# A change to a kernel

A Trainium2 kernel in raw Bass. Each change is traced through the code before it is run; then its result is given, and at the end why.

## The inputs

From the reference program:

~~~python
D_MODEL = 1024
BATCH = 1
SEQ = 256
DEPTH = 2
ROPE_THETA = 500000.0
EPS = 1e-6
NEG = -1e30
Q_BLOCK = 128
GROUP_WIDTH = D_MODEL // 4
D_MIX = 4 * GROUP_WIDTH
MLA_HEADS = 4
MLA_NOPE = 64
MLA_ROPE = 32
MLA_QK = MLA_NOPE + MLA_ROPE
MLA_V = GROUP_WIDTH // MLA_HEADS
MLA_Q_RANK = 256
MLA_KV_RANK = 128
CONV_WIDTH = 3
SG_CHUNK = 128
SG_GROUPS = 4
SG_GDIM = GROUP_WIDTH // SG_GROUPS
MOBA_HEADS = 4
MOBA_HD = GROUP_WIDTH // MOBA_HEADS
MOBA_ROT = MOBA_HD // 4
MOBA_BLOCK = 256
MOBA_TOPK = 3
SPLIT_SIZES = (
    MLA_Q_RANK, MLA_KV_RANK, MLA_ROPE, GROUP_WIDTH,
    GROUP_WIDTH, GROUP_WIDTH, GROUP_WIDTH, GROUP_WIDTH,
    GROUP_WIDTH, GROUP_WIDTH, GROUP_WIDTH,
    GROUP_WIDTH, GROUP_WIDTH, GROUP_WIDTH, GROUP_WIDTH,
)
D_IN = 3488
GRID_W = 64
N_HEADS = 16
HEAD_DIM = D_MODEL // N_HEADS
NA_ROWS = 8
NA_COLS = 16
NA_QCOLS = NA_COLS
NA_KCOLS = 2 * NA_COLS
GQA_KV_HEADS = 4
GQA_GROUP = N_HEADS // GQA_KV_HEADS
ROPE_THETA_2 = 10000.0
N_GROUPS = 4
TOP_K = 2
def setup_inputs(seed=0):
    out = dict(first_inputs(seed))
    for name, value in second_inputs(seed + 1).items():
        if name != "x":
            out[name + "_2"] = value
    return out
def setup_inputs(seed=0):
    import zlib
    import numpy as np
    out = dict(_drawn_inputs(seed))
    spreads = {}
    factors = {'mla_q_norm_g': 5.778,
     'mla_kv_norm_g': 4.991,
     'mla_q_g': 7.83,
     'mla_k_nope_g': 6.844,
     'mla_k_rope_g': 8.0,
     'sg_ln_g': 3.03,
     'sg_ln_b': 4.871,
     'moba_q_g': 7.915,
     'moba_k_g': 8.0,
     'ada_b_2': 4.471,
     'na_rpb_2': 7.134,
     'gqa_q_norm_2': 31.033,
     'gqa_k_norm_2': 29.135,
     'moe_b_group_2': 4.688,
     'moe_b_expert_2': 8.0}
    for name, (base, spread) in spreads.items():
        noise = np.random.default_rng([zlib.crc32(name.encode()), seed]).standard_normal(out[name].shape)
        drawn = base * np.exp(spread * noise) if base else spread * noise
        out[name] = __import__('jax').numpy.asarray(drawn.astype(out[name].dtype))
    for name, factor in factors.items():
        out[name] = (out[name] * factor).astype(out[name].dtype)
    return out
~~~

## The kernel

This version passes the check below. Parts that the changes do not touch are left out, as marked.

~~~python
import itertools
from contextlib import ExitStack
import numpy as np
import concourse.bass as bass
from concourse import mybir
F32 = mybir.dt.float32
I32 = mybir.dt.int32
ALU = mybir.AluOpType
ACT = mybir.ActivationFunctionType
AX = mybir.AxisListType.X
P = 128
NT = 2
D = 1024
NC = 8
DEPTH = 2
# ... lines 16 to 25 left out
CQ, CKV, KR, GA, CH, CB, CC, GB, SU, SV, GC, MQ, MK, MV, GD = (
# ... lines 27 to 30 left out
    0, 128, 256, 384, 512, 640, 896, 920, 928, 992, 1056, 1184, 1312, 1344)
# ... lines 32 to 65 stand in the diff
    0, 6976, 9024, 11072, 13120, 15168, 17216, 19264, 21312, 22912, 23680, 24192, 24896)
# ... lines 67 to 69 left out
        self.e, self.sem, self.n, self.past, self.last = e, sem, 0, {}, None
    def wait_ge(self, sem, value):
        if self.past.get(sem.name, 0) < value:
            self.past[sem.name] = value
            self.e.wait_ge(sem, value)
    def step(self, ins):
        ins.then_inc(self.sem, 1)
        self.n += 1
        self.last = (self.sem, self.n)
        return self.last
    def tell(self, ins, sem, value):
        ins.then_inc(sem, 1)
        self.last = (sem, value)
        return self.last
    def chain(self):
        if self.last:
            self.wait_ge(*self.last)
def bcast(a, ax, n):
    u = a.unsqueeze(ax)
    sh = list(u.shape)
    sh[ax] = n
    return u.to_broadcast(sh)
def kxn(w, j0, n):
    return w[:, j0:j0 + n].rearrange("(p c) n -> p c n", p=P)
def program(nc, A, out):
    with ExitStack() as ctx:
        def sb(name, shape, dt=F32):
            return ctx.enter_context(nc.sbuf_tensor(name, shape, dt))
        sems = {}
        def sem(name):
            if name not in sems:
                sems[name] = ctx.enter_context(nc.semaphore("s_" + name))
            return sems[name]
# ... lines 103 to 110 left out
        ccol = sb("ccol", [P, 8])
        abc = sb("abc", [P, DEPTH, 48])
# ... lines 113 to 122 stand in the diff
        posi = sb("posi", [P, NT], I32)
        posf = sb("posf", [P, NT])
# ... lines 125 to 127 left out
        ones = sb("ones", [P, 128])
# ... lines 129 to 134 left out
        def view(o, *dims):
            n = 1
            for d in dims:
                n *= d
            v = AR[:, o:o + n]
            if len(dims) == 2:
                v = v.rearrange("p (a b) -> p a b", a=dims[0])
            if len(dims) == 3:
                v = v.rearrange("p (a b c) -> p a b c", a=dims[0], b=dims[1])
            return v
        BIG = view(A_BIG, NT, D_IN)
        XN = view(A_XN, NT, D)
        HT = view(A_HT, NC, 256)
        YT = view(A_YT, NC, 256)
# ... lines 149 to 158 left out
        sgw = view(A_SGW, 4, 128)
# ... lines 160 to 166 stand in the diff
        QF = SSF[:, 1280:2048].rearrange("p (t n) -> p t n", t=NT)
        KV = YT[:, 0:4, :].rearrange("p a n -> p (a n)").rearrange("p (t n) -> p t n", t=NT)
# ... lines 169 to 197 left out
        GT = [[view(6144 + 256 * w + 128 * f, NT * 2 * 2, 16).rearrange("p (t a o) d -> p t a o d", t=NT, a=2)
# ... lines 199 to 215 left out
        G2 = [mpart[:, 512 * j:512 * j + 512] for j in range(2)]
# ... lines 217 to 228 left out
        def filled(*name):
            b, n = RESULT[name]
            return sem(f"filled{b}"), n
        def drained(*name):
            b, n = RESULT[name]
            return sem(f"drained{b}"), n
        def bank(*name):
            return banks[RESULT[name][0]]
        PIECE, BEFORE, DONE = {}, {}, {}
# ... lines 238 to 240 left out
        def plan():
# ... lines 242 to 251 left out
            for l in range(DEPTH):
                for f in LOADS[l]:
                    if f == "ada":
                        put(("ada", next(n_ada)), RING)
                    else:
# ... lines 257 to 263 stand in the diff
                if i:
# ... lines 265 to 271 stand in the diff
                    for j in range(4):
# ... lines 273 to 277 left out
        def loaded(*name):
            s, n = PIECE[name]
# ... lines 280 to 287 stand in the diff
                g = []
# ... lines 289 to 324 left out
        def gates2(i, n):
            return drained("g2", i, n)
        block = ctx.enter_context(nc.Block())
        @block.tensor
        def _(eng):
            pe = Engine(eng, sem("pe"))
            def begin(b, *name):
                if n_results[b]:
                    pe.wait_ge(sem(f"drained{b}"), n_results[b])
                n_results[b] += 1
                RESULT[name] = b, n_results[b]
                return banks[b]
            def end(ins, *name):
                ins.then_inc(filled(*name)[0], 1)
# ... lines 339 to 341 left out
            def product(o, pairs):
                for i, (l, r) in enumerate(pairs):
                    ins = eng.matmul(o, l, r, start=i == 0, stop=i == len(pairs) - 1)
                return ins
# ... lines 346 to 357 left out
            n_tot = itertools.count()
            def next_bank():
# ... lines 360 to 370 stand in the diff
                pe.wait_ge(sem("lpart"), i + 1)
                end(product(o[:, 0:72], [(ones[:, :], LPART)]), "lsum", i)
            def first_layer(l):
                def chunk(seg, t, b, j0, n):
                    o = begin(b, "in", l, seg, t)
                    pe.wait_ge(*loaded("in", l, seg))
# ... lines 377 to 381 left out
                def section(seg, k, b):
                    o = begin(b, "in", l, seg, k)
                    pe.wait_ge(*loaded("in", l, seg))
# ... lines 385 to 393 left out
                def spatial():
                    o = begin(next_bank(), "spat", l)
                    pe.wait_ge(sem("ones"), 1)
# ... lines 397 to 409 left out
                def deviations():
                    o = begin(2, "rsb", l)
                    pe.wait_ge(sem("ones"), 1)
                    pe.wait_ge(sem("rsd"), l + 1)
                    end(product(o[:, 0:256], [(ones[:, :], diag[:, 0:256])]), "rsb", l)
                todo = list(FILL[l])
# ... lines 416 to 422 stand in the diff
                            chunk("qk", int(f[-1]), next_bank(), MQ, 512)
                        elif f[:-1] in SEG:
# ... lines 425 to 437 left out
                pe.wait_ge(sem("cq"), l + 1)
# ... lines 439 to 492 left out
                for j in range(2):
# ... lines 494 to 501 stand in the diff
                                         drained("o", ("mix", l), 2 * t))[m])
                            for x in range(2):
                                ins = eng.matmul(o[:, :], BIG[:, x, OUTS[m] + 128 * t:OUTS[m] + 128 * t + 128],
# ... lines 505 to 511 stand in the diff
                for i in range(n + 2):
# ... lines 513 to 535 left out
                    if i >= 2:
# ... lines 537 to 541 left out
                        for x in range(2):
                            for kt in range(nkt):
                                for b in range(2):
                                    ins = eng.matmul(o[64 * b:64 * b + 64, 128 * x:128 * x + 128], g["v"][2 * x + b][kt],
# ... lines 546 to 557 stand in the diff
                for h in range(2):
                    o = begin(2 * t + h, "nT", n, t, h)
# ... lines 560 to 565 left out
            def raw_cols(i, t):
                xv = X[:, t, :].rearrange("p (k c) -> p c k", c=NC)
                pe.wait_ge(sem("raw"), 2 * i + t + 1)
                for h in range(2):
                    o = begin(h, "nT", 2 * i, t, h)
                    for a in range(4):
# ... lines 572 to 593 stand in the diff
                for f in ("o10", "o11"):
                    common(i, f)
                logits(i, 0)
# ... lines 597 to 606 stand in the diff
                    kind, a = f[0], [int(x) for x in f[1:]]
                    if kind in "kq":
                        name = "qkv", 0, a[0] // 4 + (2 if kind == "k" else 0)
                        w = piece(name, NC, 512)
                        pe.wait_ge(*loaded(*name))
                        c0 = 128 * (a[0] % 4)
                        ins = product(o[:, :], [(w[:, c, c0:c0 + 128], HT[:, c, :]) for c in range(NC)])
                    elif kind == "p":
# ... lines 615 to 617 left out
                        pe.wait_ge(*loaded(*name))
                        for x in range(2):
                            c0 = 128 * (b % 4 + x)
                            ins = product(o[:, 128 * x:128 * x + 128],
                                          [(w[:, c, c0:c0 + 128], HT[:, c, 128 * t:128 * t + 128]) for c in range(NC)])
                    else:
# ... lines 624 to 626 left out
                        pe.wait_ge(*loaded(*name))
                        c0 = 256 * (r % 2)
# ... lines 629 to 637 left out
                todo = list(NA_ROUNDS)
# ... lines 639 to 645 stand in the diff
                            common(0, f)
# ... lines 647 to 657 left out
            def grouped():
                def unit(f):
                    o = begin(next_bank(), "gqa", f)
                    kind, a = f[0], [int(x) for x in f[1:]]
                    if kind in "kq":
# ... lines 663 to 665 left out
                        pe.wait_ge(*loaded(*name))
# ... lines 667 to 673 left out
                    else:
                        j, t = a
                        pe.wait_ge(sem("roped"), ROPED.index(f"q{j}{t}") - 1)
                        for c in range(4):
# ... lines 678 to 700 stand in the diff
                        else:
# ... lines 702 to 707 left out
                fill_bank[0] = [7, 2, 3]
# ... lines 709 to 727 stand in the diff
                pe.wait_ge(sem("asg"), i + 1)
# ... lines 729 to 732 left out
            def experts(i):
# ... lines 734 to 744 left out
                for q in range(NQ):
# ... lines 746 to 750 left out
                    for j in range(4):
                        o = begin(2 + j % 2, "gu", i, q, j)
                        for m in range(2):
                            name = "gu", i, 4 * q + j, m
                            w = piece(name, NC, 512)
                            pe.wait_ge(*loaded(*name))
# ... lines 757 to 771 left out
                    o = begin(4, "gsT", i, q)
                    pe.wait_ge(sem("gs"), 8 * i + q + 1)
# ... lines 774 to 781 stand in the diff
                    def down(n):
                        o = begin(5 + n, "dn", i, q, n)
                        for j in range(4):
                            pe.wait_ge(*drained("aT", i, q, j))
                        for f in range(4):
                            for j in range(4):
# ... lines 788 to 793 left out
                                pe.wait_ge(*loaded(*name))
# ... lines 795 to 869 left out
        def _(eng):
            v = Engine(eng, sem("v"))
            def tt(o, a, b, op):
                return eng.tensor_tensor(o, a, b, op)
# ... lines 874 to 877 left out
            def stt(o, a, s, b, op0, op1):
                return eng.scalar_tensor_tensor(out=o, in0=a, scalar=s, in1=b, op0=op0, op1=op1)
            def red(o, a, op):
                return eng.tensor_reduce(o, a, AX, op)
            def free(ins, *name):
                return v.tell(ins, *drained(*name))
# ... lines 884 to 912 left out
            def ada(steps):
# ... lines 914 to 926 stand in the diff
                    ins = stt(acc, w, ccol[:, c:c + 1], acc, ALU.mult, ALU.add)
                    if c < NC - 1:
                        v.step(ins)
# ... lines 930 to 955 stand in the diff
# ... lines 956 to 996 left out
                def gated_conv():
                    v.wait_ge(sem("gate"), 4 * l + 4)
# ... lines 999 to 1005 stand in the diff
# ... lines 1006 to 1008 left out
                def gated_spatial():
                    v.wait_ge(*filled("spat", l))
# ... lines 1011 to 1016 left out
                def spatial_variance():
# ... lines 1018 to 1023 left out
                    v.tell(ts(st[:, 60:62], ba[:, :, 1], EPS, ALU.add), sem("svar"), l + 1)
                def spatial_norm():
                    v.wait_ge(sem("srs"), l + 1)
                    v.chain()
                    for t in range(NT):
                        ins = ts(svv[:, t, :], svv[:, t, :], ba[:, t, 0:1], ALU.subtract, st2[:, 24 + t:25 + t], ALU.mult)
                        if t:
                            v.tell(ins, sem("svn"), l + 1)
# ... lines 1032 to 1046 left out
                v.tell(ts(st[:, 32:34], st[:, 32:34], 1.0 / D, ALU.mult, EPS, ALU.add), sem("xvar"), l + 1)
# ... lines 1048 to 1052 left out
                v.wait_ge(*filled("in", l, "cq", 1))
# ... lines 1054 to 1065 left out
                v.tell(tt(sect(CKV, 128), sect(CKV, 128), rn(1, 128), ALU.mult), sem("cq"), l + 1)
# ... lines 1067 to 1096 left out
                v.wait_ge(*drained("in", l, "cq", 0))
# ... lines 1098 to 1140 left out
                for j in range(2):
                    for t in range(NT):
                        xx = X[:, t, 512 * j:512 * j + 512]
# ... lines 1144 to 1153 stand in the diff
                def gated(j):
# ... lines 1155 to 1157 left out
                    v.wait_ge(sem("gate"), 4 * tag[1] + g["kind"])
# ... lines 1159 to 1219 left out
            def norm_columns(n, i, k):
# ... lines 1221 to 1224 left out
                v.step(tt(COMB[:, n, 1], LNC[:, 1, n], sc, ALU.mult))
# ... lines 1226 to 1232 stand in the diff
                    v.chain()
                    ins = red(LPART[:, 36 * w:36 * w + 36], LTMP.rearrange("p c n -> p n c"), ALU.add)
# ... lines 1235 to 1250 left out
            def logits(i, t):
# ... lines 1252 to 1254 left out
                free(stt(tmp, lsum[:, 0, :], bn_a[:, t, 0:1], bank("rt", i, t)[:, 0:36], ALU.mult, ALU.add), "rt", i, t)
                v.chain()
# ... lines 1257 to 1263 stand in the diff
                v.chain()
                ins = stt(X[:, t, o], X[:, t, o], ALPHA, TMP[:, 0:256], ALU.mult, ALU.add)
# ... lines 1266 to 1272 left out
            def side(i, tokens, more):
                for f in tokens:
                    kind = f[0]
                    if kind == "+":
# ... lines 1277 to 1282 stand in the diff
                        router_sums(i)
# ... lines 1284 to 1302 left out
            def neighbourhood():
                for b in (1, 3):
                    v.wait_ge(*filled("mT", 0, b))
                    for ci in range(2):
# ... lines 1307 to 1309 left out
                        if ci:
# ... lines 1311 to 1325 stand in the diff
                            tb = cst[:, k + 32 * t:k + 32 * t + 32].rearrange("p (a d) -> p a d", a=2)
# ... lines 1327 to 1339 left out
                def rotate(f):
# ... lines 1341 to 1346 left out
                    c1, c2, s1, s2 = [bcast(GT[int(f[0] == "k")][w][:, t, :, o, :], 1, nh) for w in range(2) for o in range(2)]
# ... lines 1348 to 1359 left out
                    v.tell(eng.tensor_copy(KDUP[:, t], bcast(x, 2, 2)), sem("kdup"), t + 1)
                def more(f):
                    if f[0] == "v":
# ... lines 1363 to 1369 stand in the diff
                todo = list(GQA_SIDE)
# ... lines 1371 to 1380 left out
            def router(i):
# ... lines 1382 to 1413 left out
                v.tell(tt(eg, lg, bcast(mg, 2, 4), ALU.subtract), sem("eg"), i + 1)
# ... lines 1415 to 1446 left out
            def experts(i, chosen):
# ... lines 1448 to 1463 left out
                for q in range(NQ):
# ... lines 1465 to 1470 left out
                    for j in range(4):
# ... lines 1472 to 1487 left out
                        for t in range(NT):
                            ins = tt(GS[u][:, t, :].rearrange("p (e s) -> p e s", e=4), SEL[u][t],
                                     bcast(gates[:, t, 4 * q:4 * q + 4], 2, CAP), ALU.mult)
                            if t:
                                v.tell(ins, sem("gs"), 8 * i + q + 1)
                            else:
# ... lines 1494 to 1502 stand in the diff
                    if q + 1 < NQ:
# ... lines 1504 to 1533 left out
                    def end():
                        for n in range(2):
                            down(n)
                            combine(n)
# ... lines 1538 to 1606 left out
        def _(eng):
            s = Engine(eng, sem("a"))
            def act(o, a, f, **kw):
                return eng.activation(o, a, f, **kw)
            def free(ins, *name):
                return s.tell(ins, *drained(*name))
# ... lines 1613 to 1622 left out
            def first_layer(l):
# ... lines 1624 to 1692 left out
                for t in range(NT):
                    s.wait_ge(*drained("in", l, "qk", t))
# ... lines 1695 to 1747 left out
            def outputs(tag, j):
                t, g = divmod(j, 4)
                s.wait_ge(*filled("o", tag, j))
# ... lines 1751 to 1757 stand in the diff
# ... lines 1758 to 1774 left out
            def normed(i, t):
                s.wait_ge(*filled("pT", TAG[i], 7, 1))
# ... lines 1777 to 1796 stand in the diff
# ... lines 1797 to 1803 left out
                def take(f):
                    o = bank("na", f)[:, 0:256]
                    kind, a = f[0], [int(x) for x in f[1:]]
# ... lines 1807 to 1821 left out
# ... lines 1822 to 1836 stand in the diff
# ... lines 1837 to 1853 left out
# ... lines 1854 to 1868 stand in the diff
# ... lines 1869 to 1871 left out
            def experts(i):
# ... lines 1873 to 1886 left out
                for q in range(NQ):
                    for j in range(4):
# ... lines 1889 to 1892 left out
# ... lines 1893 to 1900 stand in the diff
                o_pe, o_v, o_s = sem(f"o_pe{i}"), sem(f"o_v{i}"), sem(f"o_s{i}")
                own = Engine(eng, o_s)
# ... lines 1903 to 1928 left out
        def _(eng):
            g = Engine(eng, sem("g"))
            def tt(o, a, b, op):
                return eng.tensor_tensor(o, a, b, op)
# ... lines 1933 to 1935 left out
            def small(dst, src, name):
                eng.dma_start(dst, src).then_inc(sem(name), 16)
# ... lines 1938 to 1947 left out
            def norm_before(i):
                g.wait_ge(*drained("o", TAG[i], 7))
# ... lines 1950 to 1972 left out
            def first_layer(l):
# ... lines 1974 to 1989 left out
                g.wait_ge(sem("svar"), l + 1)
                rsqrt(st2[:, 24:26], st[:, 60:62], "srs", l + 1)
                svv = sect(SV, 256)
                g.wait_ge(sem("svn"), l + 1)
# ... lines 1994 to 1997 left out
            g.tell(eng.memset(ones[:, :], 1.0), sem("ones"), 1)
# ... lines 1999 to 2003 left out
            g.wait_ge(*loaded("in", 0, "cq"))
# ... lines 2005 to 2012 stand in the diff
            small(qkn[:, :], A["gqa_qk_norm"].unsqueeze(0).to_broadcast([P, 128]), "in2")
# ... lines 2014 to 2045 left out
        def _(eng):
            sp = Engine(eng, sem("sp"))
            def load(dst, src, *name):
                held = BEFORE[name]
                s, _ = PIECE[name]
                if held in PARTS:
                    parts, first = PARTS[held]
                    h = dst.shape[1] // parts
                    for k in range(parts):
                        if k < parts - 1:
                            sp.wait_ge(sem("parts"), first + k)
                        else:
                            sp.wait_ge(*DONE[held])
                        eng.dma_start(dst[:, h * k:h * k + h, :], src[:, h * k:h * k + h, :]).then_inc(sem(f"slot{s}"), 16)
                    return
                if held:
                    sp.wait_ge(*DONE[held])
# ... lines 2063 to 2088 left out
            def ada(n):
                i, j = divmod(n, 12)
                rect(A["ada_w"][i], 512 * j, 512, "ada", n)
# ... lines 2092 to 2233 left out
~~~

## The check

Each version is built for the chip and then run in the instruction-level simulator with its race detector on. The run must end, and the outputs must be finite and agree with the reference within bounds. A version can fail by a data race, a semaphore race, a deadlock, NaN or inf, wrong values, a read of memory that it has not written, or a refusal by the build. The simulator fills memory that was never written with NaN and refuses most reads of bytes that still belong to an earlier tile.

## Change 1, to the kernel above

~~~diff
--- before.py
+++ after.py
@@ -32,34 +32,31 @@
 RING = 5
 EXTRA = 4
 ORDER = (0, 2, 1, 3)
+ADA_IN = 4
 NE = 32
 NQ = NE // 4
 CAP = 32
 SEG = {"qk": MQ, "v": MV, "a": GA, "b": CB, "g": GB, "s": SV}
 PLAIN = (("v", 0), ("s", 0))
-FILL = tuple((("qk0",), ("qk1",) + one, ("v0",), ("v1", "tot"), ("s0",), ("s1", "Sd"), ("a0",), ("a1", "Sc", "Sa"),
-              ("b1", "tot"), ("b0",), ("g1", "tot"), ("g0",), ("spat", "tot", "Sb")) for one in ((), ("tot",)))
-MIX_SIDE = tuple(((), one, (), ("ext", "v1"), (), (), ("s1", "svar", "ada", "bd"), ("a0", "svn", "ada"),
-                  ("a1", "ada"), ("b1", "z", "ext", "ada"), ("b0", "conv", "ada"), ("g1", "su", "ext", "ada"), ("g0",),
+FILL = tuple((("qk0",), ("qk1",) + one, ("v0",), ("v1",), ("s0",), ("s1", "Sd"), ("a0",), ("a1", "Sc", "Sa"),
+              ("b1", "tot"), ("b0",), ("g1",), ("g0",), ("spat", "tot", "Sb")) for one in ((), ("tot",)))
+MIX_SIDE = tuple(((), one, (), ("v1",), (), (), ("s1", "svar", "ada", "bd"), ("a0", "svn", "ada"),
+                  ("a1", "ada"), ("b1", "z", "ext", "ada"), ("b0", "conv", "ada"), ("g1", "su", "ada"), ("g0",),
                   ("spat", "gb")) for one in ((), ("ext",)))
 OUTS = (GA, GB, GC, GD)
-LOADS = (("cq", "qk", "v", "ada", "s", "a", "ada", "b", "ada", "g", "ada", 0, "ada", 1, "ada"),
-         ("cq", "ada", "qk", "v", "ada", "s", "a", "ada", "b", "ada", "g", "ada", 0, "ada", 1, "ada"))
+LOADS = (("cq", "qk", "v", "ada", "s", "a", "ada", "b", "ada", "g", "ada", 0, "ada", 1, "ada", "ada"),
+         ("cq", "ada", "qk", "v", "ada", "s", "a", "ada", "b", "ada", "g", "ada", 0, "ada", 1, "ada", "ada"))
 NA_FIRST = ("k0", "k1", "q0", "q1")
-NA_ROUNDS = (("t13", "k2", "k3", "q2", "q3"), ("t14", "v00", "v10", "k4", "k5", "p04"),
-             ("t15", "v01", "v11", "k6", "k7", "p06"), ("t16", "v02", "v12"), ("t17", "v03", "v13"),
-             ("p14", "g0", "g1", "g2", "g3"), ("p16", "l", "o00"), ("o01",), ("o02",), ("o03",))
-NA_SIDE = ((), ("x13", "+", "+"), ("x14", "+", "+"), ("x15", "+", "+"), ("x16", "+", "+"), ("x17", "+", "+"),
-           ("m", "+", "+"), ("l", "o00"), ("o01",), ("o02", "o03", "s"))
-NA_LOADS = ((2, 378), (0, 378), ("ada", 13, 355), (3, 426), (4, 408), ("ada", 14, 374), (1, 466), ("ada", 15, 393),
-            (5, 448), ("ada", 16, 409), ("ada", 17, 426), ("ada", 18, 439), ("ada", 19, 452),
-            ("wo", 0, 498), ("wo", 1, 505))
-GQA_ROUNDS = (("q01",), ("r10",), ("q11",), ("r01",), ("t21",), ("r11",),
-              ("o00",), ("l", "o01"), ("o02", "t22"), ("o03",))
-GQA_SIDE = (("x20", "v10"), ("w10",), ("v01", "+", "w01"), ("+",), ("v11", "+", "w11"), ("+",), ("x21", "n", "+"), ("m", "+", "o00"),
-            ("l", "o01"), ("o02", "x22", "o03", "s"))
-GQA_LOADS = ((2, 14), (0, 39), (1, 52), ("ada", 20, 8), ("ada", 21, 53), ("wo", 0, 115), ("wo", 1, 123), ("ada", 22, 70),
-             ("ada", 23, 85))
+NA_ROUNDS = (("t7", "k2", "k3", "q2", "q3"), ("t8", "v00", "v10", "k4", "k5", "p04"), ("v01", "v11", "k6", "k7", "p06"),
+             ("t9", "v02", "v12"), ("v03", "v13"), ("t10", "p14", "g"), ("p16", "l", "o00"), ("t11", "o01"), ("o02",), ("o03",))
+NA_SIDE = (("+",), ("x7", "+", "+"), ("x8", "+", "+"), ("+", "+"), ("x9", "+", "+"), ("+", "+"), ("m", "x10", "+"),
+           ("l", "d", "o00"), ("x11", "o01"), ("o02", "o03", "s"))
+NA_LOADS = ((2, 355), (0, 355), ("ada", 15, 335), (3, 400), (4, 385), ("ada", 16, 341), ("ada", 17, 353), (1, 440),
+            ("ada", 18, 365), (5, 425), ("ada", 19, 377), ("ada", 20, 389), ("ada", 21, 402), ("ada", 22, 414), ("wo", 0, 470),
+            ("wo", 1, 477), ("ada", 23, 428))
+GQA_ROUNDS = (("q01",), ("r10",), ("q11",), ("r01",), (), ("r11",), ("o00",), ("l", "o01"), ("o02",), ("o03",))
+GQA_SIDE = (("v10",), ("w10",), ("v01", "w01"), ("d",), ("v11", "w11"), (), ("n",), ("m", "o00"), ("l", "o01"), ("o02", "o03", "s"))
+GQA_LOADS = ((2, 14), (0, 39), (1, 52), ("wo", 0, 105), ("wo", 1, 113))
 ROPED = ("k0", "k1", "q00", "q10", "q01", "q11")
 TAG = ("na", "gqa")
 A_BIG, A_XN, A_HT, A_YT, A_WA, A_SS, A_EE, A_ET, A_ROWS, A_UQ, A_UKV, A_SGW, A_END = (
@@ -113,10 +110,9 @@
         mod = sb("mod", [P, DEPTH, 48])
         mpart = sb("mpart", [P, 1024])
         diag = sb("diag", [P, 512])
-        dsum = sb("dsum", [P, 8])
         lsum = sb("lsum", [P, 2, 36])
         cw = sb("cw", [P, DEPTH, 6])
-        grow = sb("grow", [P, D])
+        mpart2 = sb("mpart2", [P, 1024])
         wr = sb("wr", [P, DEPTH, 8, 36])
         br = sb("br", [P, DEPTH, 36])
         qkn = sb("qkn", [P, 128])
@@ -160,7 +156,8 @@
         JUNK = view(A_EE, D)
         GB_ = view(A_ROWS, D)
         TMP = view(A_ROWS + 1024, 512)
-        PART = [mpart[:, 0:512], mpart[:, 512:1024], view(A_ROWS + 1536, 512), view(A_ROWS + 2048, 512)]
+        PART = [mpart, mpart2]
+        GROW = view(A_ROWS + 1536, 512)
         ident = cst[:, K_ID:K_ID + 128]
         cqT = XN[:, 0, 0:512].rearrange("p (c n) -> p c n", c=2)
         ckT = XN[:, 0, 512:768]
@@ -257,7 +254,7 @@
                         put(("out", l, f) if f in (0, 1) else ("in", l, f), RING)
             for *f, when in NA_LOADS:
                 put(("wo", 0, f[1]) if f[0] == "wo" else ("ada", f[1]) if f[0] == "ada" else ("qkv", 0, *f), RING, when)
-            for k, when in enumerate((486, 487, 510, 505)):
+            for k, when in enumerate((460, 461, 482, 477)):
                 age[RING + k] = when
             now[0] = 1000
             for i in range(DEPTH):
@@ -265,7 +262,7 @@
                     base = now[0]
                     for *f, when in GQA_LOADS:
                         put(("ada", f[1]) if f[0] == "ada" else ("wo", 1, f[1]) if f[0] == "wo" else ("qkv", 1, *f), RING, base + when)
-                    for k, when in enumerate((95, 96, 128, 122)):
+                    for k, when in enumerate((85, 86, 118, 112)):
                         age[RING + k] = base + when
                     now[0] = base + 200
                 for q in range(NQ):
@@ -280,8 +277,8 @@
             return sem(f"slot{s}"), 16 * n
         def piece(name, c, n):
             return slots[PIECE[name][0]][:, 0:c * n].rearrange("p (c n) -> p c n", c=c)
-        def part(n):
-            return PART[n % 2 if n < 13 else (n - 11) % 4]
+        def gate_diagonal(n):
+            return diag if n == 2 else GROW
         def softmax_groups():
             out = {}
             for l in range(DEPTH):
@@ -360,11 +357,21 @@
                 b = fill_bank[0].pop(0)
                 fill_bank[0].append(b)
                 return b
-            def total(n, b):
-                o = begin(b, "adaT", n)
+            def total(m):
+                o = begin(next_bank(), "adaT", m)
                 pe.wait_ge(sem("ones"), 1)
-                pe.wait_ge(sem("ada"), n + 1)
-                end(product(o[:, :], [(ones[:, :], part(n))]), "adaT", n)
+                pe.wait_ge(sem("ada"), 2 * m + 2)
+                a = PART[m % 2][:, :].rearrange("p (k c) -> p c k", c=NC)
+                for c in range(NC):
+                    ins = eng.matmul(o[:, c:c + 1], a[:, c, :], ones[:, 0:1], start=True, stop=True)
+                end(ins, "adaT", m)
+            def gate_rows(n, to, *name):
+                o = [begin(to[h], *name, h) for h in range(2)]
+                pe.wait_ge(sem("ones"), 1)
+                pe.wait_ge(sem("gd"), n + 1)
+                for h in range(2):
+                    r = slice(64 * h, 64 * h + 64)
+                    end(eng.matmul(o[h][:, :], ones[r, :], gate_diagonal(n)[r, :], start=True, stop=True), *name, h)
             def router_sums(i, b):
                 o = begin(b, "lsum", i)
                 pe.wait_ge(sem("ones"), 1)
@@ -416,7 +423,7 @@
                 def fill():
                     for f in todo.pop(0) if todo else ():
                         if f == "tot":
-                            total(next(n_tot), next_bank())
+                            total(next(n_tot))
                         elif f == "spat":
                             spatial()
                         elif f[:-1] == "qk":
@@ -494,8 +501,6 @@
                     w = piece(("out", l, j), NC, 512)
                     pe.wait_ge(*loaded("out", l, j))
                     for t in range(NT):
-                        if j and t:
-                            total(next(n_tot), next_bank())
                         o = begin(4 + (2 * j + t) % 3, "out", l, j, t)
                         for k, m in enumerate((3, 0, 2, 1)):
                             pe.wait_ge(*(drained("o", ("mix", l), 2 * t + 1), (sem("gb"), l + 1), drained("spat", l),
@@ -505,7 +510,7 @@
                                                  w[:, 2 * m + x, :], start=k + x == 0, stop=k + x == 4)
                         end(ins, "out", l, j, t)
                     DONE["out", l, j] = filled("out", l, j, 1)
-                total(next(n_tot), next_bank())
+                total(next(n_tot))
             def attend(tag, ready, fill, values=lambda j: None):
                 groups = GROUPS[tag]
                 n = len(groups)
@@ -546,12 +551,6 @@
                                                      ET[j % 2][:, (2 * b + x) * nkt + kt, :],
                                                      start=kt == 0, stop=kt == nkt - 1)
                         end(ins, "o", tag, j)
-            def gate_rows(name, i, k, j, b):
-                o = begin(b, name, i, j)
-                r = 32 * (2 * i + k)
-                pe.wait_ge(sem("ones"), 1)
-                end(eng.matmul(o[:, :], ones[r:r + 1, :], grow[r:r + 1, 512 * j:512 * j + 512], start=True, stop=True),
-                    name, i, j)
             def norm_cols(n, t):
                 xv = X[:, t, :].rearrange("p (k c) -> p c k", c=NC)
                 pe.wait_ge(sem("xn"), 2 * n + t + 1)
@@ -572,22 +571,19 @@
                         ins = turn(o[:, 128 * a:128 * a + 128], xv[:, 4 * h + a, :])
                     end(ins, "nT", 2 * i, t, h)
             def common(i, f):
+                if f == "g":
+                    gate_rows(2 * i, (next_bank(), next_bank()), "g1", i)
+                    return
                 o = begin(next_bank(), TAG[i], f)[:, 0:256]
-                kind, a = f[0], [int(x) for x in f[1:]]
-                if kind == "g":
-                    r = 64 * i
-                    pe.wait_ge(*drained("adaT", 12 * i + 5))
-                    ins = eng.matmul(o[:, :], ones[r:r + 1, :], grow[r:r + 1, 256 * a[0]:256 * a[0] + 256], start=True, stop=True)
-                else:
-                    t, q = a
-                    name = "wo", i, q // 2
-                    w = piece(name, NC, 512)
-                    pe.wait_ge(*loaded(*name))
-                    for n in range(4):
-                        pe.wait_ge(*drained("o", TAG[i], 4 * t + n))
-                    c0 = 256 * (q % 2)
-                    ins = product(o[:, :], [(YT[:, c, 128 * t:128 * t + 128], w[:, c, c0:c0 + 256]) for c in range(NC)])
-                    DONE[name] = filled(TAG[i], f)
+                t, q = [int(x) for x in f[1:]]
+                name = "wo", i, q // 2
+                w = piece(name, NC, 512)
+                pe.wait_ge(*loaded(*name))
+                for n in range(4):
+                    pe.wait_ge(*drained("o", TAG[i], 4 * t + n))
+                c0 = 256 * (q % 2)
+                ins = product(o[:, :], [(YT[:, c, 128 * t:128 * t + 128], w[:, c, c0:c0 + 256]) for c in range(NC)])
+                DONE[name] = filled(TAG[i], f)
                 end(ins, TAG[i], f)
             def output(i):
                 raw_cols(i, 0)
@@ -597,10 +593,7 @@
                 for f in ("o12", "o13"):
                     common(i, f)
                 raw_cols(i, 1)
-                total(5 * i + 18, 6)
                 logits(i, 1)
-                if not i:
-                    total(19, 5)
             def neighbourhood():
                 def unit(f):
                     o = begin(next_bank(), "na", f)[:, 0:256]
@@ -639,7 +632,7 @@
                 def fill():
                     for f in todo.pop(0):
                         if f[0] == "t":
-                            total(int(f[1:]), next_bank())
+                            total(int(f[1:]))
                         elif f == "l":
                             router_sums(0, next_bank())
                         elif f[0] in "go":
@@ -678,23 +671,18 @@
                             ins = turn(o[:, 128 * c:128 * c + 128], QKV[:, t, 512 * j + 128 * c:512 * j + 128 * c + 128])
                     end(ins, "gqa", f)
                 fill_bank[0] = [4, 5, 6, 7]
-                for f in ("g0", "g1", "g2", "g3"):
-                    common(1, f)
+                common(1, "g")
                 for t in range(NT):
                     norm_cols(1, t)
                 for f in ("k0", "k1", "q00", "K0", "K1", "q10", "r00"):
                     unit(f)
-                    if f == "q00":
-                        total(20, next_bank())
                 fill_bank[0] = [7]
                 todo = list(GQA_ROUNDS)
                 def fill():
                     if len(todo) == 3:
                         fill_bank[0] = [7, 0, 1]
                     for f in todo.pop(0):
-                        if f[0] == "t":
-                            total(int(f[1:]), next_bank())
-                        elif f == "l":
+                        if f == "l":
                             router_sums(1, next_bank())
                         elif f[0] in "go":
                             common(1, f)
@@ -709,19 +697,15 @@
                 output(1)
             def logits(i, t):
                 o = begin(2 + t, "rt", i, t)
-                pe.wait_ge(sem("in2"), 16 * (8 + DEPTH))
+                pe.wait_ge(sem("in2"), 16 * (ADA_IN + DEPTH))
                 wait_norm_cols(2 * i, t)
                 end(product(o[:, 0:36], [(HT[:, c, t * 128:(t + 1) * 128], wr[:, i, c, :]) for c in range(NC)]), "rt", i, t)
             def busy(n, b):
                 pe.wait_ge(sem(f"drained{b}"), n_results[b])
                 for _ in range(n):
                     eng.matmul(banks[b][:, :], ident, cst[:, K_TRI:K_TRI + 512], start=True, stop=True)
-            def second_gates(i, j):
-                pe.wait_ge(*drained("adaT", 12 * i + 10 + j))
-                gate_rows("g2", i, 1, j, 1 if j and not i else 7)
             def router(i):
-                for j in range(2 - i):
-                    second_gates(i, j)
+                gate_rows(2 * i + 1, (7, 1), "g2", i)
                 busy(2 + i, 4)
                 up = cst[:, K_UP:K_UP + 128]
                 o = begin(4, "pos", i)
@@ -774,8 +758,6 @@
                     for t in range(NT):
                         ins = turn(o[:, 128 * t:128 * t + 128], GS[u][:, t, :])
                     end(ins, "gsT", i, q)
-                    if i and not q:
-                        second_gates(i, 1)
                     hidden(3)
                     if q + 1 < NQ:
                         gather(q + 1)
@@ -914,13 +896,13 @@
                 for _ in range(steps):
                     n, c = divmod(n_ada[0], NC)
                     n_ada[0] += 1
-                    acc = part(n)
+                    acc = PART[n // 2 % 2][:, 512 * (n % 2):512 * (n % 2) + 512]
                     w = piece(("ada", n), NC, 512)[:, c, :]
                     if not c:
                         v.wait_ge(sem("silc"), 1)
                         v.wait_ge(*loaded("ada", n))
-                        if n > 1:
-                            v.wait_ge(*filled("adaT", n - 2 if n < 15 else n - 4))
+                        if n > 3:
+                            v.wait_ge(*filled("adaT", n // 2 - 2))
                         v.step(ts(acc, w, ccol[:, 0:1], ALU.mult))
                         continue
                     v.chain()
@@ -930,26 +912,28 @@
                     else:
                         DONE["ada", n] = v.tell(ins, sem("ada"), n + 1)
             n_tot = itertools.count()
-            def extract(n):
-                i, j = divmod(n, 12)
-                k, hf = divmod(j, 2)
-                v.wait_ge(sem("in2"), 16 * (8 + DEPTH))
-                v.wait_ge(*filled("adaT", n))
-                if k in (2, 5):
-                    r = 32 * (2 * i + k // 3)
-                    o = grow[r:r + 1, 512 * hf:512 * hf + 512]
-                    free(stt(o, bank("adaT", n)[r:r + 1, :], 1.0, o, ALU.add, ALU.add), "adaT", n)
-                    return
-                h = slice(64 * hf, 64 * hf + 64)
-                own = diag[h, :].rearrange("p (k c) -> p k c", c=8)
-                free(tt(own, bank("adaT", n)[h, :].rearrange("p (k c) -> p k c", c=8), bcast(ident[h, h], 2, 8), ALU.mult),
-                     "adaT", n)
-                v.chain()
-                v.step(red(dsum[h, :], own.rearrange("p k c -> p c k"), ALU.add))
-                if hf:
-                    v.chain()
-                    v.tell(stt(mod[:, i, 8 * k:8 * k + 8], dsum[:, :], 1.0 if k in (1, 4) else 0.0,
-                               abc[:, i, 8 * k:8 * k + 8], ALU.add, ALU.add), sem("mod"), 4 * i + (0, 1, 2, 3)[k - k // 3] + 1)
+            def extract(m):
+                i, k = divmod(m, 6)
+                v.wait_ge(sem("in2"), 16 * (ADA_IN + DEPTH))
+                v.wait_ge(*filled("adaT", m))
+                free(stt(mod[:, i, 8 * k:8 * k + 8], bank("adaT", m)[:, 0:8], 1.0 if k % 3 else 0.0, abc[:, i, 8 * k:8 * k + 8],
+                         ALU.add, ALU.add), "adaT", m)
+            def gate_rows(n):
+                i, k = n // 2, (2, 5)[n % 2]
+                if n == 1:
+                    for h in range(2):
+                        v.wait_ge(*filled("g1", 0, h))
+                if n == 3:
+                    v.wait_ge(sem("gs"), 8)
+                v.chain()
+                for h in range(2):
+                    r = slice(64 * h, 64 * h + 64)
+                    ins = tt(gate_diagonal(n)[r, :].rearrange("p (k c) -> p k c", c=8), bcast(ident[r, r], 2, 8),
+                             bcast(mod[r, i, 8 * k:8 * k + 8], 1, 64), ALU.mult)
+                    if h:
+                        v.tell(ins, sem("gd"), n + 1)
+                    else:
+                        v.step(ins)
             def first_layer(l):
                 def rn(k, n):
                     return R3[:, :, k:k + 1].to_broadcast([P, NT, n])
@@ -999,7 +983,7 @@
                     v.chain()
                     v.tell(tt(sect(GB, 256), sect(GB, 256), sect(CB, 256), ALU.mult), sem("gb"), l + 1)
                 def spatial_shifts():
-                    v.wait_ge(sem("in2"), 16 * (8 + DEPTH))
+                    v.wait_ge(sem("in2"), 16 * (ADA_IN + DEPTH))
                     v.wait_ge(sem("x"), 48)
                     v.tell(tt(SGD, bcast(ident, 1, 4), bcast(sgb[:, l, :], 2, 128), ALU.mult), sem("sgd"), l + 1)
                 def gated_tokens():
@@ -1144,10 +1128,9 @@
                         v.wait_ge(*filled("out", l, j, t))
                         free(tt(xx, xx, bank("out", l, j, t)[:, :], ALU.add), "out", l, j, t)
                         if not (j and t):
-                            if j or not t:
+                            if not (j or t):
                                 extract(next(n_tot))
-                            if not j:
-                                ada(8)
+                            ada(8)
             def attend(tag, settle, bias=None):
                 groups = GROUPS[tag]
                 n = len(groups)
@@ -1226,7 +1209,10 @@
                 v.chain()
                 v.tell(tt(COMB[:, n, 1], COMB[:, n, 1], sh, ALU.add), sem("comb"), i + 1)
             def router_weights(i):
-                v.wait_ge(sem("in2"), 16 * (8 + DEPTH))
+                if i:
+                    for h in range(2):
+                        v.wait_ge(*filled("g1", 1, h))
+                v.wait_ge(sem("in2"), 16 * (ADA_IN + DEPTH))
                 for w in range(2):
                     v.chain()
                     v.step(tt(LTMP, wr[:, i, :, :], bcast(COMB[:, 2 * i, w, :], 2, 36), ALU.mult))
@@ -1257,7 +1243,8 @@
                 v.step(stt(R_L[:, t, :], tmp, st2[:, t:t + 1], lsum[:, 1, :], ALU.mult, ALU.add))
             def out_quarter(i, t, q):
                 o, f = slice(256 * q, 256 * q + 256), f"o{t}{q}"
-                v.wait_ge(*drained(TAG[i], "g3"))
+                v.wait_ge(*drained("g1", i, 0))
+                v.wait_ge(*drained("g1", i, 1))
                 v.wait_ge(*filled(TAG[i], f))
                 v.chain()
                 free(tt(TMP[:, 0:256], bank(TAG[i], f)[:, 0:256], GB_[:, o], ALU.mult), TAG[i], f)
@@ -1277,6 +1264,8 @@
                         ada(4)
                     elif kind == "x":
                         extract(int(f[1:]))
+                    elif kind == "d":
+                        gate_rows(2 * i + 1)
                     elif kind == "m":
                         router_weights(i)
                     elif kind == "l":
@@ -1311,15 +1300,16 @@
                             free(ins, "mT", 0, b)
                         else:
                             v.step(ins)
-                extract(12)
+                extract(6)
                 norm_columns(0, 0, 3)
-                ada(8)
+                gate_rows(0)
+                ada(24)
                 todo = list(NA_SIDE)
                 attend("na", lambda: side(0, todo.pop(0), None), lambda n: (sem(f"nab{n % 2}"), 16 * (n // 2 + 1)))
                 output(0)
             def grouped():
                 last_cols()
-                v.wait_ge(sem("in2"), 16 * (8 + DEPTH))
+                v.wait_ge(sem("in2"), 16 * (ADA_IN + DEPTH))
                 for w in range(2):
                     for f, k in enumerate((K_COS, K_SIN)):
                         for t in range(NT):
@@ -1363,7 +1353,6 @@
                         variance("q" + f[1:])
                     else:
                         rotate("q" + f[1:])
-                ada(8)
                 for f in ROPED[0:3]:
                     variance(f)
                     rotate(f)
@@ -1494,9 +1483,8 @@
                                 v.step(ins)
                         if q + 1 < NQ:
                             select(i, q + 1)
-                        if not q:
-                            for n in (23,) if i else (18, 19):
-                                extract(n)
+                        if not q and not i:
+                            gate_rows(2)
                     v.wait_ge(*filled("gsT", i, q))
                     free(eng.tensor_copy(GST[u], bank("gsT", i, q)[:, 0:256]), "gsT", i, q)
                     hidden(3)
@@ -1751,7 +1739,8 @@
                 free(act(YT[:, 2 * g:2 * g + 2, 128 * t:128 * t + 128],
                          bank("o", tag, j)[:, 0:256].rearrange("p (x n) -> p x n", x=2), ACT.Copy), "o", tag, j)
             def early_cols(t):
-                s.wait_ge(sem("mod"), 6)
+                s.wait_ge(*drained("adaT", 6))
+                s.wait_ge(*drained("adaT", 7))
                 for h in range(1 if t else 2):
                     s.wait_ge(*filled("nT", 1, t, h))
                     for a in range(4):
@@ -1777,20 +1766,18 @@
                 s.wait_ge(sem("shift"), 2 * i + t + 1)
                 s.tell(act(XH[:, t, :].rearrange("p (c k) -> p c k", c=NC), X[:, t, :].rearrange("p (k c) -> p c k", c=NC),
                            ACT.Identity, bias=st2[:, 52 + t:53 + t], scale=st2[:, t:t + 1]), sem("xn"), 4 * i + t + 1)
-            def common(i, f):
-                c0 = 256 * int(f[1])
-                s.wait_ge(*filled(TAG[i], f))
-                free(act(GB_[:, c0:c0 + 256], bank(TAG[i], f)[:, 0:256], ACT.Copy), TAG[i], f)
+            def gate_rows(i, name, o):
+                for h in range(2):
+                    s.wait_ge(*filled(name, i, h))
+                    free(act(o[:, 512 * h:512 * h + 512], bank(name, i, h)[:, :], ACT.Copy), name, i, h)
             def output(i):
                 raw_cols(i, 0)
                 normed(i, 0)
                 raw_cols(i, 1)
                 normed(i, 1)
-            def second_gates(i, j):
-                s.wait_ge(*filled("g2", i, j))
-                free(act(G2[j], bank("g2", i, j)[:, :], ACT.Copy), "g2", i, j)
             def neighbourhood():
-                s.wait_ge(sem("mod"), 2)
+                s.wait_ge(*drained("adaT", 0))
+                s.wait_ge(*drained("adaT", 1))
                 for b in (0, 2):
                     s.wait_ge(*filled("mT", 0, b))
                     for ci in range(2):
@@ -1822,15 +1809,14 @@
                 todo = list(NA_ROUNDS)
                 def settle():
                     for f in todo.pop(0):
-                        if f[0] == "g":
-                            common(0, f)
+                        if f == "g":
+                            gate_rows(0, "g1", GB_)
                         elif f[0] not in "tlo":
                             take(f)
                 attend("na", settle)
                 output(0)
             def grouped():
-                for f in ("g0", "g1", "g2", "g3"):
-                    common(1, f)
+                gate_rows(1, "g1", GB_)
                 for t in range(NT):
                     early_cols(t)
                 def take(f):
@@ -1854,15 +1840,12 @@
                 todo = list(GQA_ROUNDS)
                 def settle():
                     for f in todo.pop(0):
-                        if f[0] == "g":
-                            common(1, f)
-                        elif f[0] not in "tlo":
+                        if f[0] not in "tlo":
                             take(f)
                 attend("gqa", settle)
                 output(1)
             def router(i):
-                for j in range(2 - i):
-                    second_gates(i, j)
+                gate_rows(i, "g2", mpart)
                 s.chain()
                 eg, e2 = rt(104, NT, 4), rt(90, NT)
                 s.wait_ge(sem("eg"), i + 1)
@@ -1893,8 +1876,6 @@
                         elif q:
                             s.wait_ge(*drained("gu", i, q - 1, j + 2))
                         s.tell(act(SG[j % 2], bank("gu", i, q, j)[:, 0:128], ACT.Silu), sem("silu"), n + 1)
-                    if i and not q:
-                        second_gates(i, 1)
                     if q + 1 < NQ:
                         gather(q + 1)
             def overflow(i):
@@ -2005,8 +1986,6 @@
             layer_loads(0)
             small(sgb[:, :, :], A["sg_b"], "in2")
             small(abc[:, :, :], A["ada_b_cols"], "in2")
-            for i in range(4):
-                small(grow[32 * i:32 * i + 1, :], A["ada_b_g"][i:i + 1, :], "in2")
             small(br[:, :, :], A["moe_b"].unsqueeze(0).to_broadcast([P, DEPTH, 36]), "in2")
             for i in range(DEPTH):
                 small(wr[:, i, :, :], A["moe_wr"][i].rearrange("(p c) n -> p c n", p=P), "in2")
~~~

### Trace

1. Hunks in order.
 - Tables: `ADA_IN = 4`; fewer "tot"/"ext"; one more "ada" load per layer; new NA and GQA rounds, sides and loads.
 - Buffers: `dsum` and `grow` go; `mpart2` [P,1024] comes; `PART` is two 1024-wide buffers; `GROW` is AR at A_ROWS+1536.
 - Slot ages change; `gate_diagonal` picks `diag` or `GROW`.
 - PE: `total(m)` uses 8 one-column matmuls; `gate_rows` waits on "gd"; the old per-quarter gates and the totals inside the outputs go.
 - Vector: `ada` waits, `extract(m)`, `gate_rows(n)`, output-loop `ada(8)`, `router_weights`, `out_quarter`, token "d".
 - Scalar: waits on "mod" become `drained("adaT", ...)`; `gate_rows` fills GB_ and mpart.
 - Pool: four `grow` loads on "in2" go.

2. Does "in2" still reach its waits? Remaining loads are sgb, abc, br, two wr and qkn: 6. The waits ask 16*(4+2)=96. Earlier it was 10 loads against 16*(8+2). Every printed wait uses the new constant.

3. Is the column form right? `a = PART[..].rearrange("p (k c) -> p c k")`, so `a[:, c, :]` is [128,128] with step 8, and `o[k, c]` is the sum over p of column 8k+c. The old diagonal extraction put column 512*hf+8k'+c at row 64*hf+k', the same place. Each matmul has start and stop on its own column, so clearing the bank's bits loses no data. `stt` takes one PSUM input and `abc` from SBUF. The added 1.0 applies for k=1,2,4,5, as the scales and the old gate rows had it.

4. Gate rows: for half h, `diag[64h+k, 8k+c] = mod[64h+k, c]`. Ones over those 64 rows give output column 512h+8k+c, natural order. Shapes are [64,64,8] on all three operands, all starting in the same quadrant. The two row tiles write different banks (7 and 1, or two `next_bank()` results), which keeps away from the row-tile collision that the Trainium skill's PSUM page warns of.

5. Counts of totals and extracts. Layer 0 totals: b1→0, spat→1, end→2. Layer 1: qk1→3, b1→4, spat→5, end→6. Printed extracts: b1→0, out(0,0)→1, then in layer 1 three more, then `extract(6)`. One is missing between. The old code printed 5+6=11 extracts before `extract(12)`, also one short of 12, so a left-out call supplies one. With it: 2 at layer 1's start, 3, 4, 5, then 6. The counts agree.

6. Counts of ada tiles. Old: 6+7=13 loads in the mixers, with six "ada" tokens and two `ada(8)` per layer. Thirteen tiles fit tokens of 4 steps (3 tiles) plus 2 tiles plus left-out tiles of 1 and 2. New: 7+8=15, the extra one being `ada(8)` at out(1,0). NA: `ada(24)` is 3 tiles, and 12 "+" of 4 steps make 6: tiles 15 to 23, exactly the nine loads. GQA has none and does none.

7. Does each total get its tiles? Layer 0: total 0 at round b1 needs 2 (1 left out, s1+a0 one). Total 1 at spat needs 4: b0+g1 bring it. Total 2 needs 6: out(0,0), out(0,1). Layer 1: total 3 needs 8 (7 plus one early tile, which the old n=6 total at round 1 also required). Totals 4, 5, 6 need 10, 12, 14, met by the same tokens. NA: t7 needs 16, t8 18, both from `ada(24)`. t9 at round 3 needs 20, four "+", and five are done by side 2. t10 at round 5 needs 22, eight "+", and nine are done by side 4. t11 at round 7 needs 24, and the twelfth "+" is in side 6.

8. Is a PART half overwritten while PE reads it? Tile n waits `filled("adaT", n // 2 - 2)` for n>3. Tile 4 waits total 0, tile 8 waits total 2, tile 14 waits total 5, tile 16 waits total 6: all issued earlier. Tile 18, begun in side 0, waits t7, the first token of round 0. Tile 20 (side 2) waits t8 of round 1; tile 22 (side 4) waits t9 of round 3. The pair of tiles is covered, since the buffer is freed only after its own total.

9. Could side 0 deadlock through the slots? By ages, tile 16 follows 15, 17 follows 16, piece 1 follows 17, and tile 18 follows qkv piece 2 (355), finished by k3 in round 0. Vector in side 0 thus needs t7, k2 and k3 issued, while t7's bank is drained only by x7 in side 1. With three or more fill banks k3 needs no drained t7; with two it would hang. The NA `fill_bank` setting and `put` are left out, so this stays a risk and not a finding. Later: piece 5 follows piece 0 (q3); x7 comes before the side-1 "+" that needs tile 19, so t7's bank is freed first. Tile 21 follows piece 4, done in round 2, and is wanted in side 3.

10. The g token in round 5 begins two banks. It may wait for x10 in side 6; that side runs m and then x10, and `router_weights(0)` has no wait on g1, so no cycle appears.

11. "gd" order: n=0 before NA attention, 1 at side 7, 2 in experts(0), 3 in GQA side 3. PE asks 1, 2, 3, 4 in that order. Sources: mod 2, 5, 8, 11 are extracted before each (x8 side 2, x11 side 8), and `v.chain()` precedes the reads.

12. Reuse of GROW: n=1 waits `filled("g1", 0, h)` for both halves. n=3 follows PE's g2 read of layer 0 through the whole expert phase and waits gs at 8. In NA the same bytes were PART entry 2 for tile 13 at the same place; A_UQ overlap is past layer 1. Whether output or router views touch them before PE's g2 is in left-out lines. `diag` for n=2 is protected from LTMP, if shared, by the new g1 wait in `router_weights(1)`.

13. mpart as G2: total 10 reads mpart in round 5 and Scalar writes it after `filled("g2", ...)`, later on PE's queue, where matmuls complete in program order. Tile 20/21 writes are earlier still. mpart2 has its own space, equal to the removed `grow`.

14. Scalar's new waits: old mod≥2 meant k=0,1 of layer 0, now adaT 0 and 1; old 6 meant layer 1, now adaT 6 and 7. The drain increment rides on the instruction that writes `mod`, so it also signals the data. `out_quarter` waits both g1 drains, which Scalar raises after writing GB_.

15. Forecast: counts, layouts and protections agree in every printed place. The riskiest new access is the side-0 step of tile 18, closed against PE's read by `filled("adaT", 7)`, with the fill-bank number unseen. A pass is expected; a hang there is the main alternative.

Verdict before the run: it passes the check (chance of passing: 77 in 100).

### Result

The version passed the check. It also gave the right result on a Trainium2 chip.

## Why change 1 passed

A near version deadlocked:

~~~text
DeadlockException: Deadlock detected!
simulate(): machine quiescent with 21 timeline(s) still parked — deadlock:
  core 0 I-15817: parked on SemWait { wait: SyncWait { sync_type: semaphore, id: 115, ant_name: Some("s_filled7"), wait_mode: sem_ge_imm, wait_value: Some(48), wait_reg: None }, receive_overhead_ns: 7 }
  core 0 I-18817: parked on SemWait { wait: SyncWait { sync_type: semaphore, id: 182, ant_name: Some("s_nm"), wait_mode: sem_ge_imm, wait_value: Some(24), wait_reg: None }, receive_overhead_ns: 8 }
[cut]
~~~

From that version to this one:

~~~diff
--- before.py
+++ after.py
@@ -56,5 +56,5 @@
             ("wo", 1, 477), ("ada", 23, 428))
 GQA_ROUNDS = (("q01",), ("r10",), ("q11",), ("r01",), (), ("r11",), ("o00",), ("l", "o01"), ("o02",), ("o03",))
-GQA_SIDE = (("v10",), ("w10",), ("v01", "w01"), ("d",), ("v11", "w11"), ("n",), ("m",), ("l", "o00"), ("o01",), ("o02", "o03", "s"))
+GQA_SIDE = (("v10",), ("w10",), ("v01", "w01"), ("d",), ("v11", "w11"), (), ("n",), ("m", "o00"), ("l", "o01"), ("o02", "o03", "s"))
 GQA_LOADS = ((2, 14), (0, 39), (1, 52), ("wo", 0, 105), ("wo", 1, 113))
 ROPED = ("k0", "k1", "q00", "q10", "q01", "q11")
~~~

The most fragile place is bank 7 in the GQA fill. `fill_bank[0] = [7]` holds until `len(todo) == 3`, so round 6 puts `o00` in bank 7. Round 7 then switches to `[7, 0, 1]` and pops 7 first, so `router_sums(1, next_bank())` also begins in bank 7. `begin` waits for `drained7` to cover every earlier result there, and only Vector's `out_quarter` drains `o00`. Vector must therefore drain `o00` before it waits for the row sums. `GQA_SIDE` now does so: side 7 is `("m", "o00")` and side 8 is `("l", "o01")`. The side before change 1 had the same order, with `"m", "+", "o00"` ahead of `"l", "o01"`.

The near version lacks the empty entry and has `("l", "o00")` in side 7. Vector then waits for lsum in bank 7 while PE waits for `o00` in bank 7 to be drained. The message shows a wait on `s_filled7` for 48, likely that Vector wait. The `s_nm` wait for 24 is likely downstream. The rule comes from the code: the engine that drains a bank's earlier result must do so before it waits for the bank's next one. The NA lists keep `l` before `o00` on both engines, so their order agrees.

The trace in hindsight. The forecast was right. The pass was supported by the tile, total and semaphore counts of steps 2 and 5 to 8, which recount correctly. The order of `o00` and `l` in bank 7 of the GQA rounds, the closest hazard, was never examined; step 6 touched GQA only for its ada tiles. Steps 5, 6 and 7 inferred a left-out call or tile, step 9 rested on the unseen `put` and NA bank list, and step 12 on unseen views. The result settles the doubt of step 9 as no hang, and shows no fault from the GROW reuse in step 12.

To carry over. When a change moves tokens between per-round lists of two engines, list for each PSUM bank the order in which PE begins results and check that the draining engine frees each one before it waits for the next, most of all where the fill has a single bank.
